# A change to a kernel

A Trainium2 kernel in raw Bass. Each change is traced through the code before it is run; then its result is given, and at the end why.

## The inputs

From the reference program:

~~~python
D_MODEL = 1024
BATCH = 1
SEQ = 512
DEPTH = 2
DEC_BATCH = 1
DEC_SEQ = 2048
PAST_LEN = 128
H_A = 6
HEAD_A = 64
A_W = H_A * HEAD_A
LORA_W = 64
LORA_A = 64
DECAY_SCALE = math.exp(-0.5)
H_B = 6
D_NOPE = 64
D_ROPE = 32
D_QK = D_NOPE + D_ROPE
D_V = 64
B_W = H_B * D_V
Q_RANK = 192
KV_RANK = 128
ROPE_THETA = 10000.0
Q_BLOCK = 128
C_GROUPS = 4
C_W = 256
C_GW = C_W // C_GROUPS
CHUNK = 128
D_MIX = A_W + B_W + C_W
CONV_W = 3
A_CONV_COLS = 3 * A_W + 2 * LORA_W + 2 * LORA_A
IN_COLS = A_CONV_COLS + A_W + Q_RANK + KV_RANK + D_ROPE + B_W + 3 * C_W
NORM_EPS = 1e-6
GN_EPS = 64e-5
kernel_name = "hybrid_rwkv7_mla_gmlp_encoder"
_drawn_inputs = setup_inputs
def setup_inputs(seed: int = 0) -> dict:
    key = jax.random.key(seed)
    ks = jax.random.split(key, 32)
    n = lambda i, shape: jax.random.normal(ks[i], shape, jnp.float32)
    D = D_MODEL
    conv_base = jnp.array([0.25, 1.0, 0.25], jnp.float32)[None, :, None]
    return {
        'x_prompt': n(0, (BATCH, SEQ, D)),
        'x_sample': n(1, (DEC_BATCH, DEC_SEQ, D)),
        'c_prompt': n(2, (BATCH, D)),
        'c_sample': n(3, (DEC_BATCH, D)),
        'norm_w': 1.0 + 0.02 * n(4, (DEPTH, D)),
        'ada_w': n(5, (DEPTH, D, 3 * D)) * (0.5 * D ** -0.5),
        'ada_b': 0.1 * n(6, (DEPTH, 3 * D)),
        'w_in': n(7, (DEPTH, D, IN_COLS)) * D ** -0.5,
        'conv_a': conv_base + 0.1 * n(8, (DEPTH, CONV_W, A_CONV_COLS)),
        'decay_w0': 0.5 * n(9, (DEPTH, 2, A_W)),
        'decay_up': n(10, (DEPTH, 2, LORA_W, A_W)) * (0.5 * LORA_W ** -0.5),
        'iclr_a0': 0.5 * n(11, (DEPTH, 2, A_W)),
        'iclr_up': n(12, (DEPTH, 2, LORA_A, A_W)) * (0.5 * LORA_A ** -0.5),
        'k_k': 0.85 + 0.05 * n(13, (DEPTH, A_W)),
        'k_a': 1.0 + 0.05 * n(14, (DEPTH, A_W)),
        'r_k': 0.1 * n(15, (DEPTH, H_A, HEAD_A)),
        'gn_w': 1.0 + 0.02 * n(16, (DEPTH, A_W)),
        'gn_b': 0.02 * n(17, (DEPTH, A_W)),
        'q_norm_w': 1.0 + 0.02 * n(18, (DEPTH, Q_RANK)),
        'w_uq': n(19, (DEPTH, Q_RANK, H_B * D_QK)) * Q_RANK ** -0.5,
        'kv_norm_w': 1.0 + 0.02 * n(20, (DEPTH, KV_RANK)),
        'w_ukv': n(21, (DEPTH, KV_RANK, H_B * (D_NOPE + D_V))) * KV_RANK ** -0.5,
        'qk_q_norm_w': 1.0 + 0.02 * n(22, (DEPTH, D_QK)),
        'qk_k_norm_w': 1.0 + 0.02 * n(23, (DEPTH, D_QK)),
        'sgu_ln_w': 1.0 + 0.02 * n(24, (DEPTH, C_W)),
        'sgu_ln_b': 0.02 * n(25, (DEPTH, C_W)),
        'w_s': n(26, (DEPTH, C_GROUPS, CHUNK, CHUNK)) * (0.5 * CHUNK ** -0.5),
        'b_s': 1.0 + 0.1 * n(27, (DEPTH, C_GROUPS, CHUNK)),
        'w_out': n(28, (DEPTH, D_MIX, D)) * D_MIX ** -0.5,
    }
def setup_inputs(seed=0):
    import zlib
    import numpy as np
    out = dict(_drawn_inputs(seed))
    spreads = {}
    factors = {'norm_w': 3.784,
     'decay_up': 3.206,
     'k_k': 200.0,
     'k_a': 3.819,
     'gn_w': 187.608,
     'gn_b': 190.743,
     'q_norm_w': 26.461,
     'w_uq': 3.477,
     'kv_norm_w': 29.683,
     'qk_q_norm_w': 29.965,
     'qk_k_norm_w': 27.729,
     'sgu_ln_w': 52.528,
     'sgu_ln_b': 48.112,
     'b_s': 12.842}
    for name, (base, spread) in spreads.items():
        noise = np.random.default_rng([zlib.crc32(name.encode()), seed]).standard_normal(out[name].shape)
        drawn = base * np.exp(spread * noise) if base else spread * noise
        out[name] = __import__('jax').numpy.asarray(drawn.astype(out[name].dtype))
    for name, factor in factors.items():
        out[name] = (out[name] * factor).astype(out[name].dtype)
    return out
~~~

## The kernel

This version passes the check below. Parts that the changes do not touch are left out, as marked.

~~~python
import itertools
import math
from contextlib import ExitStack, contextmanager
import numpy as np
import concourse.bass as bass
from concourse import mybir
F32 = mybir.dt.float32
ALU = mybir.AluOpType
ACT = mybir.ActivationFunctionType
AX = mybir.AxisListType
P = 128
D = 1024
# ... lines 13 to 15 left out
G = 512
NG = T // G
TPG = G // P
# ... lines 19 to 21 left out
BA = HA * DH // P
CH = 64
NCONV = 11
# ... lines 25 to 30 left out
Z_CQ, Z_CKV, Z_KR, Z_GB, Z_U, Z_V, Z_GC, WT = 0, 192, 320, 352, 736, 992, 1248, 1504
LEVELS = (2, 4, 8, 16, 32)
C_NORM, C_CONV, C_W0, C_A0, C_KK, C_KA, C_RK, C_GNW, C_GNB, C_QN, C_KVN, C_BS, C_ALL = np.cumsum(
# ... lines 34 to 63 left out
class Chain:
    def __init__(self, eng, sem):
        self.eng, self.sem, self.n = eng, sem, 0
    def link(self, ins):
        self.n += 1
        ins.then_inc(self.sem, 1)
        return self.n
    def wait(self, n=None):
        self.eng.wait_ge(self.sem, self.n if n is None else n)
def build(nc, d):
    ctx = ExitStack()
    with ctx:
# ... lines 76 to 79 left out
        col = sb("col", [P, C_ALL])
# ... lines 81 to 83 left out
        sems = dict(nc=nc, d=d, ps=ps, kc=kc, col=col, amod=amod, eps=eps, ident=ident)
# ... lines 85 to 113 left out
def modulation(l, wf, nc, d, ps, kc, col, amod, eps, ident):
    NW = 3 * D // 512
    with ExitStack() as ctx:
# ... lines 117 to 124 left out
        with stage(nc, "arrived weights silu made turned rows_s sent chain k0 k1 k2 k3 k4 k5 k6 k7") as (
# ... lines 126 to 139 left out
            def _(a):
                a.dma_start(col[:, :], d["cols"][bass.ds(l * P, P), :]).then_inc(arrived, 16)
# ... lines 142 to 158 left out
            def _(v):
# ... lines 160 to 167 left out
                for g in range(NG):
                    s = min(g, 1)
                    v.tensor_copy(amod[:, g, 1, :], mc[:, 0:8, s])
                    v.scalar_tensor_tensor(amod[:, g, 0, :], mc[:, 8:16, s], 1.0, col[:, C_NORM:C_NORM + 8],
                                           ALU.add, ALU.mult)
def feature_projection(l, wf, nc, d, ps, kc, col, amod, eps, ident):
# ... lines 174 to 279 left out
def token_projection(l, nc, d, ps, kc, col, amod, eps, ident):
    with ExitStack() as ctx:
# ... lines 282 to 288 left out
        zc = sb("zc", [P, NCONV, G + 2])
        cv = sb("cv", [P, NCONV, G])
# ... lines 291 to 295 left out
        kk = sb("kk", [P, BA, G])
# ... lines 297 to 304 left out
        pieces = [(j, c, min(c + 512, WT)) for j in range(TPG) for c in range(0, WT, 512)]
        for u in pieces:
            tiles.add(u, "act")
        uses = Uses(4, 4)
        for m in range(BA):
            uses.add(("kk", m), "act")
        for m in range(BA):
            uses.add(("bonus", m), "dve")
        for e in range(2):
            for m in range(BA):
                uses.add(("w", e, m), "act")
            for m in range(BA):
                uses.add(("a", e, m), "act")
        PT = len(pieces) // TPG
        def load_h(sp, j, g, loaded):
            sp.dma_start(hT[:, :, j * P:(j + 1) * P], d["ht"][:, bass.ds(g * G + j * P, P)].rearrange("(k p) t -> p k t", p=P)).then_inc(loaded, 16)
        with stage(nc, "up h_first chain") as (block, up, h_first, chain):
            @block.sync
            def _(sp):
                for j in range(TPG - 1):
                    load_h(sp, j, 0, h_first)
                sp.wait_ge(h_first, 16 * (TPG - 1))
                sp.dma_start(dup[:, 0, :], d["decay_up"][bass.ds(l * P, P), :]).then_inc(up, 16)
                sp.dma_start(dup[:, 1, :], d["iclr_up"][bass.ds(l * P, P), :]).then_inc(up, 16)
                sp.dma_start(wt[:, :, :], d["w_t"][:, bass.ds(l * KD, KD), :]).then_inc(up, 16)
                sp.wait_ge(up, 48)
            @block.vector
            def _(v):
                v.tensor_scalar(km[:, :], col[:, C_KA:C_KA + BA], -1.0, 1.0, ALU.mult, ALU.add).then_inc(chain, 1)
                for m in range(BA):
                    v.tensor_scalar(rkb[:, m, :], kc[:, K_BD:K_BD + P], col[:, C_RK + m:C_RK + m + 1], None,
                                    ALU.mult).then_inc(chain, 1)
        with nc.Fori(0, NG) as g:
            with stage(nc, "h_in h_next z_filled z_out piece_sent0 piece_sent1 piece_sent2 dir_sent z_in0 z_in1 z_in2 z_in3 ga_in edges first conv lora_in squares filled act_out dve_out keys scaled_out decayed inverse sent chain gated") as (
                    block, h_in, h_next, z_filled, z_out, piece_sent0, piece_sent1, piece_sent2, dir_sent, z_in0, z_in1, z_in2, z_in3, ga_in, edges, first, conv, lora_in, squares, filled, act_out, dve_out, keys, scaled_out, decayed, inverse, sent,
                    chain, gated):
                z_in = {(9, 11): z_in0, (3, 6): z_in1, (0, 3): z_in2, (6, 9): z_in3}
                piece_sent = (piece_sent0, piece_sent1, piece_sent2)
                @block.sync
                def _(sp):
                    for (m0, m1), arrived in z_in.items():
                        sp.dma_start(zc[:, m0:m1, :], d["zf"][m0 * P:m1 * P, bass.ds(g * G + 1, G + 2)].rearrange("(m p) t -> p m t", p=P)).then_inc(arrived, 16)
                    sp.dma_start(ga[:, :, :], d["zf"][NCONV * P:NFB * P, bass.ds(g * G + 2, G)].rearrange("(m p) t -> p m t", p=P)).then_inc(ga_in, 16)
                    load_h(sp, TPG - 1, g, h_in)
                    def store_direction(e):
                        sp.wait_ge(scaled_out, e + 1)
                        for m in range(BA):
                            sp.dma_start(d["sc"][(e * BA + m) * P:(e * BA + m + 1) * P, :, bass.ds(g * G, G)],
                                         sc[:, m, :, :]).then_inc(dir_sent, 16)
                        sp.dma_start(d["pe"][e * BA * P:(e + 1) * BA * P, bass.ds(g * NC8, NC8)].rearrange("(m p) t -> p m t", p=P),
                                     pes[e][:, :, :]).then_inc(dir_sent, 16)
                    for n, (j, c0, c1) in enumerate(pieces):
                        sp.wait_ge(z_out, n + 1)
                        sp.dma_start(d["zt"][bass.ds(g * G + j * P, P), c0:c1], st[:, n % NB, 0:c1 - c0]).then_inc(piece_sent[n % NB], 16)
                        if n % PT == PT - 1 and n // PT < TPG - 1:
                            load_h(sp, n // PT, (g + 1) % NG, h_next)
                        if n == 4:
                            sp.wait_ge(conv, NCONV)
                            sp.dma_start(d["sv"][:, bass.ds(g * G, G)].rearrange("(m p) t -> p m t", p=P), cv[:, 6:9, :]).then_inc(sent, 16)
                        if n == 5:
                            store_direction(0)
                    sp.wait_ge(gated, 2)
                    sp.dma_start(d["gn"][:, bass.ds(g * G, G)].rearrange("(m p) t -> p m t", p=P), ga[:, :, :]).then_inc(sent, 16)
                    sp.dma_start(d["bn"][:, bass.ds(g * G, G)].rearrange("(m p) t -> p m t", p=P), zc[:, 8:11, 0:G]).then_inc(sent, 16)
                    store_direction(1)
                    for i in range(NB):
                        sp.wait_ge(piece_sent[i], 16 * len(range(i, len(pieces), NB)))
                    sp.wait_ge(sent, 16 * 3)
                    sp.wait_ge(h_next, 16 * (TPG - 1))
                    sp.wait_ge(dir_sent, 16 * 8)
                @block.scalar
                def _(a):
                    def empty(n0, n1):
                        for n in range(n0, n1):
                            j, c0, c1 = pieces[n]
                            if n >= NB:
                                a.wait_ge(piece_sent[n % NB], 16 * (n // NB))
                            a.wait_ge(z_filled, n + 1)
                            a.activation(st[:, n % NB, 0:c1 - c0], ps[:, tiles.bank(pieces[n]), 0:c1 - c0], ACT.Copy).then_inc(z_out, 1)
                    for n, (m0, m1) in enumerate(z_in):
                        a.wait_ge(edges, 2 * n + 2)
                        for m in range(m0, m1):
                            a.activation(cv[:, m, :], zc[:, m, 0:G], ACT.Copy,
# ... lines 388 to 394 stand in the diff
                        a.wait_ge(filled, uses.ready(("kk", m)))
# ... lines 396 to 401 stand in the diff
                            empty(5, 6)
                            a.wait_ge(decayed, 1)
                        for m in range(BA):
                            a.wait_ge(filled, uses.ready(("w", e, m)))
                            a.activation(sg[:, m, :], ps[:, uses.bank(("w", e, m)), :], ACT.Sigmoid,
                                         bias=col[:, C_W0 + e * BA + m:C_W0 + e * BA + m + 1]).then_inc(act_out, 1)
                        if e:
                            empty(6, 8)
                            a.wait_ge(scaled_out, 1)
                        for m in range(BA):
                            a.wait_ge(filled, uses.ready(("a", e, m)))
                            a.activation(aa[:, m, :], ps[:, uses.bank(("a", e, m)), :], ACT.Sigmoid,
                                         bias=col[:, C_A0 + e * BA + m:C_A0 + e * BA + m + 1]).then_inc(act_out, 1)
                        if e == 0:
                            empty(4, 5)
                        a.wait_ge(decayed, 1 + e)
                        at = 1 if e == 0 else 0
                        a.activation(pw[:, :, :, at:at + CH], ip[:, :, :].rearrange("p m (c t) -> p m c t", t=CH), ACT.Exp,
                                     scale=-DECAY).then_inc(inverse, 1)
                        a.activation(ip[:, :, :], ip[:, :, :], ACT.Exp, scale=DECAY).then_inc(inverse, 1)
                    empty(8, len(pieces))
                @block.tensor
                def _(pe):
                    def project(n0, n1):
                        for n in range(n0, n1):
                            j, c0, c1 = pieces[n]
                            if n >= 4:
                                pe.wait_ge(z_out, n - 3)
                            for k in range(KD):
                                last = pe.matmul(ps[:, tiles.bank(pieces[n]), 0:c1 - c0], hT[:, k, j * P:(j + 1) * P], wt[:, k, c0:c1],
                                                 start=(k == 0), stop=(k == KD - 1))
                            last.then_inc(z_filled, 1)
                    def lora(kind, e):
                        n = "wa".index(kind)
                        for m in range(BA):
                            u = (kind, e, m)
                            f = uses.former(u)
                            pe.wait_ge(act_out if f[0] == "act" else dve_out, f[1])
                            pe.matmul(ps[:, uses.bank(u), :], dup[DH * e:DH * e + DH, n, m * P:(m + 1) * P],
                                      cv[DH * e:DH * e + DH, 9 + n, :], start=True, stop=True).then_inc(filled, 1)
                    project(0, 3)
                    pe.wait_ge(squares, 1)
                    for m in range(BA):
                        pe.matmul(ps[:, uses.bank(("kk", m)), :], kc[:, K_BD:K_BD + P], tmp[:, m, :],
                                  start=True, stop=True).then_inc(filled, 1)
                    project(3, 4)
                    for m in range(BA):
                        u = ("bonus", m)
# ... lines 450 to 468 stand in the diff
                    v.tensor_copy(halo[:, :], kc[:, K_HALO:K_HALO + 2 * NG].rearrange("p (g s) -> p g s", s=2)[:, bass.ds(g, 1), :].rearrange("p g s -> p (g s)")).then_inc(chain, 1)
                    ch.n += 1
                    ch.wait()
                    for (m0, m1), arrived in z_in.items():
# ... lines 473 to 480 stand in the diff
                        ch.wait()
                        v.scalar_tensor_tensor(cv[:, m, :], zc[:, m, 2:G + 2],
# ... lines 483 to 494 stand in the diff
                    for m in range(BA):
                        v.wait_ge(filled, uses.ready(("bonus", m)))
                        v.tensor_tensor(zc[:, 8 + m, 0:G], ps[:, uses.bank(("bonus", m)), :], cv[:, 6 + m, :], ALU.mult).then_inc(dve_out, 1)
                    ch.wait()
                    ch.link(v.reciprocal(tmp[:, :, :], tmp[:, :, :]))
                    ch.wait()
                    ch.link(v.tensor_tensor(kk[:, :, :], kk[:, :, :], tmp[:, :, :], ALU.mult))
                    rst = kc[:, K_RST:K_RST + G]
                    for e in range(2):
                        at, before = (1, 0) if e == 0 else (0, 1)
                        one = 0 if e == 0 else CH
                        v.wait_ge(act_out, uses.emptied(("w", e, BA - 1))[1])
                        pe_ = pes[e]
                        v.memset(pw[:, :, :, one:one + 1], 1.0)
                        if e:
                            v.wait_ge(scaled_out, 1)
                        for m in range(BA):
                            o, i = ip[:, m, :], sg[:, m, :]
                            if e:
                                o, i = ip[:, m, ::-1], sg[:, m, ::-1]
                            last = v.tensor_tensor_scan(o, rst, i, 0.0, ALU.mult, ALU.add)
                        last.then_inc(decayed, 1)
                        v.wait_ge(inverse, 1 + 2 * e)
                        now = pw[:, :, :, at:at + CH]
                        prev = pw[:, :, :, before:before + CH]
                        if e:
                            v.wait_ge(dir_sent, 16 * 4)
                        c4 = lambda x: x.rearrange("p m (c t) -> p m c t", t=CH)
                        ch.link(v.tensor_tensor(c4(sc[:, :, 1, :]), c4(r), now, ALU.mult))
                        ch.link(v.tensor_tensor(c4(sc[:, :, 0, :]), c4(kk[:, :, :]), prev, ALU.mult))
                        end = CH if e == 0 else 0
                        ch.link(v.tensor_copy(pe_[:, :, :], pw[:, :, :, end:end + 1].rearrange("p m c t -> p m (c t)")))
                        v.wait_ge(act_out, uses.emptied(("a", e, BA - 1))[1])
                        ch.link(v.tensor_tensor(tmp[:, :, :], aa[:, :, :], kk[:, :, :], ALU.mult))
                        ch.wait()
                        v.wait_ge(inverse, 2 + 2 * e)
                        ch.link(v.tensor_tensor(sc[:, :, 2, :], tmp[:, :, :], ip[:, :, :], ALU.mult))
                        for m in range(BA):
                            ch.link(v.tensor_scalar(aa[:, m, :], aa[:, m, :], col[:, C_KA + m:C_KA + m + 1], km[:, m:m + 1], ALU.mult, ALU.add))
                        ch.wait()
                        ch.link(v.tensor_tensor(aa[:, :, :], aa[:, :, :], k, ALU.mult))
                        ch.wait()
                        v.tensor_tensor(sc[:, :, 3, :], aa[:, :, :], ip[:, :, :], ALU.mult).then_inc(scaled_out, 1)
                        if e == 0:
                            v.wait_ge(gated, 1)
                            for m in range(BA):
                                ch.link(v.scalar_tensor_tensor(zc[:, 8 + m, 0:G], zc[:, 8 + m, 0:G], col[:, C_GNB + m:C_GNB + m + 1], zc[:, m, 0:G], ALU.add, ALU.mult))
                                last = v.tensor_scalar(ga[:, m, :], zc[:, m, 0:G], col[:, C_GNW + m:C_GNW + m + 1], None, ALU.mult)
                            last.then_inc(gated, 1)
def rwkv_scan(l, nc, d, ps, kc, col, amod, eps, ident):
    HD = HA // 2
    NH2 = 2 * HB
    QS = range(2)
    with ExitStack() as ctx:
        def sb(name, shape):
            return ctx.enter_context(nc.sbuf_tensor("scan_" + name, shape, F32))
        def each(name, shape):
            return [[sb(f"{name}{q}{e}", shape) for e in range(2)] for q in QS]
        src = each("src", [P, BA, 4, P])
        vf = each("vf", [P, BA, P])
        pend = each("pend", [P, BA, 2])
        tok = each("tok", [P, BA, 4, P])
        mats = each("mats", [P, HA, 4, P])
        u0 = each("u0", [P, BA, P])
        w1 = each("w1", [P, BA, P])
        U = each("U", [P, BA, P])
        pm = [sb(f"pm{e}", [P, 2, BA, P]) for e in range(2)]
        X = [[sb(f"X{e}{o}", [P, HD, P]) for o in range(2)] for e in range(2)]
        XT = [[sb(f"XT{e}{o}", [P, HD, P]) for o in range(2)] for e in range(2)]
        Y = [[sb(f"Y{e}{o}", [P, HD, P]) for o in range(2)] for e in range(2)]
        LT = [[sb(f"LT{e}{o}", [P, HD, P]) for o in range(2)] for e in range(2)]
        S = [[sb(f"S{e}{n}", [P, BA, P]) for n in range(4)] for e in range(2)]
        keep = sb("keep", [P, 2])
        out = [sb(f"out{e}", [P, HA * DH]) for e in range(2)]
        wuq = sb("wuq", [P, 2, HB * DQK])
        wkv = sb("wkv", [P, HB * (DN + DV)])
        wn = sb("wn", [P, NH2, DQK])
        zb = sb("zb", [P, 2, Z_GB])
        rope = sb("rope", [P, 2, DR])
        ss = sb("ss", [P, 2, 2, 2])
# ... lines 575 to 630 left out
        def scan(order, heads, tiles, tile, in_body):
# ... lines 632 to 635 left out
            with stage(nc, "in00 in01 in10 in11 z_in0 z_in1 filled act_out dve_out inverse0 pend_m masked kept o_sent0 o_sent1 chain "
# ... lines 637 to 640 left out
                z_in = (z_in0, z_in1)
# ... lines 642 to 650 left out
                def _(sp):
                    def load(q):
# ... lines 653 to 657 left out
                        sp.dma_start(zb[:, q % 2, :], d["zt"][bass.ds(tile(q, 0) * P, P), 0:Z_GB]).then_inc(z_in[q % 2], 16)
                        sp.dma_start(rope[:, q % 2, :], d["rope"][bass.ds(tile(q, 0) * P, P), :]).then_inc(z_in[q % 2], 16)
# ... lines 660 to 717 left out
                def _(a):
                    squares = work[:, 0:QR + KVR]
                    def c_squares(q):
                        a.wait_ge(z_in[q % 2], 32)
# ... lines 722 to 773 left out
                def _(v):
                    ch = Chain(v, chain)
                    if in_body:
                        ch.link(v.tensor_copy(keep[:, :], kc[:, K_KEEP:K_KEEP + NT].rearrange("p (i e) -> p i e", e=2)[:, bass.ds(i, 1), :].rearrange("p i e -> p (i e)")))
                        ch.wait()
                        for e in range(2):
                            v.tensor_scalar(S[e][0][:, :, :], S[e][0][:, :, :], keep[:, e:e + 1], None, ALU.mult).then_inc(kept, 1)
                    def c_scale(q):
                        v.wait_ge(z_in[q % 2], 32)
# ... lines 783 to 785 left out
                    def rotate(q):
                        v.wait_ge(roots, 2 * q + 2)
                        ch.link(v.tensor_tensor(qk[:, :, :], qk[:, :, :], sn[:, 0, :].unsqueeze(2).to_broadcast([P, NH2, DQK]), ALU.mult))
                        ch.wait()
                        ch.link(v.tensor_tensor(qk[:, :, :], qk[:, :, :], wn[:, :, :], ALU.mult))
                        ch.wait()
# ... lines 792 to 794 left out
                        for n, (x, y) in enumerate(((x1, cos), (x2, sin), (x2, cos), (x1, sin))):
                            ch.link(v.tensor_tensor(rt[:, n, :, :], x, y, ALU.mult))
                        ch.wait()
# ... lines 798 to 800 left out
                    for u in order:
# ... lines 802 to 812 left out
                        elif name == "L":
# ... lines 814 to 820 left out
                            ch.link(v.tensor_tensor(XT[e][o][:, :, :], mats[q % 2][e][:, o:HA:2, 0, :], mxt, ALU.mult))
                            wait_for(v, *u)
                            ch.link(v.tensor_tensor(X[e][o][:, :, :], X[e][o][:, :, :], idb, ALU.add))
                            ch.wait(ch.n - 1)
# ... lines 825 to 840 left out
                        elif name == "S":
# ... lines 842 to 848 left out
                            ch.link(v.tensor_tensor(new, b[:, 0:BA * P], old, ALU.add))
                            ch.wait()
                            v.tensor_tensor(new, new, pm[e][:, c ^ e, :, :].rearrange("p m t -> p (m t)"), ALU.mult).then_inc(dve_out, 1)
                        elif name == "C":
                            v.tensor_scalar(cT[:, 0, :], b[:, 0:P], col[:, C_QN:C_QN + 1], None, ALU.mult)
                            v.tensor_scalar(cT[0:QR - P, 1, :], b[0:QR - P, P:2 * P], col[0:QR - P, C_QN + 1:C_QN + 2], None, ALU.mult)
                            v.tensor_scalar(cT[:, 2, :], b[:, 2 * P:3 * P], col[:, C_KVN:C_KVN + 1], None, ALU.mult).then_inc(dve_out, 1)
# ... lines 856 to 988 left out
def mla_attention(l, nc, d, ps, kc, col, amod, eps, ident):
# ... lines 990 to 1130 left out
def out_projection(l, nc, d, ps, kc, col, amod, eps, ident):
# ... lines 1132 to 1134 left out
    with ExitStack() as ctx:
# ... lines 1136 to 1166 left out
        def gated(order, starts, ends, group):
# ... lines 1168 to 1171 left out
            with stage(nc, "in0 in1 in2 in3 gate_in gates silu yb_s filled act_out dve_out stats rsv lnd yc_s mean cent squared vars rsn ya_s added chain sent") as (
# ... lines 1173 to 1245 left out
                def _(v):
                    ch = Chain(v, chain)
                    heads = lambda t: t.rearrange("p (h f) -> p h f", f=DH)
                    def statistics(j):
                        v.wait_ge(arrived[j % TPG], 80)
                        ch.link(v.bn_stats(st[:, j % TPG, 0:6], z[j % TPG][:, V_:V_ + CW]))
                        ch.wait()
                        v.bn_aggr(st[:, j % TPG, 6:8], st[:, j % TPG, 0:6]).then_inc(stats, 1)
                        ch.link(v.tensor_tensor(oa[j % TPG][:, 0, :], oa[j % TPG][:, 0, :], oa[j % TPG][:, 1, :], ALU.add))
                        ch.wait()
                        ch.link(v.tensor_reduce(sm[:, j % TPG, 0, :], heads(oa[j % TPG][:, 0, :]), AX.X, ALU.add))
                        ch.wait()
                        ch.link(v.tensor_scalar(sm[:, j % TPG, 1, :], sm[:, j % TPG, 0, :], 1.0 / DH, None, ALU.mult))
                        ch.wait()
                        v.tensor_tensor(heads(oa[j % TPG][:, 0, :]), heads(oa[j % TPG][:, 0, :]), sm[:, j % TPG, 1, :].unsqueeze(2).to_broadcast([P, HA, DH]), ALU.subtract).then_inc(cent, 1)
                    def gate_b_norm_v(j):
# ... lines 1262 to 1265 left out
                        ch.link(v.tensor_scalar(vn, vn, st[:, j % TPG, 6:7], rv[:, 1, j % TPG:j % TPG + 1], ALU.subtract, ALU.mult))
                        ch.wait()
                        ch.link(v.tensor_tensor(vn, vn, ln[:, 0, :], ALU.mult))
                        ch.wait()
# ... lines 1270 to 1273 left out
                    def gate_c(j):
# ... lines 1275 to 1277 left out
                        ch.link(v.tensor_tensor(t.rearrange("p (g c) -> p g c", c=CGW), ps[:, uses.bank(u), 0:CW].rearrange("p (g c) -> p g c", c=CGW),
                                                col[:, C_BS:C_BS + CG].unsqueeze(2).to_broadcast([P, CG, CGW]), ALU.add))
                        ch.wait()
# ... lines 1281 to 1286 left out
                    def turn_a(j):
                        u = ("ya", j)
                        v.wait_ge(filled, uses.ready(u))
                        ch.link(v.tensor_tensor(yT[j][:, 0:BA, :], ps[:, uses.bank(u), 0:BA * P].rearrange("p (m t) -> p m t", t=P), gn[:, :, j * P:(j + 1) * P], ALU.mult))
                        ch.wait()
# ... lines 1292 to 1382 left out
def kernel(**i):
# ... lines 1384 to 1393 left out
    col = np.concatenate([cols(a["norm_w"]), cols(a["conv_a"]), cols(a["decay_w0"]),
# ... lines 1395 to 1399 left out
    arrays = {
        "x": np.concatenate([a["x_prompt"][0], a["x_sample"][0]], axis=0),
        "c": np.stack([a["c_prompt"][0], a["c_sample"][0]]).reshape(2, KD, P).transpose(2, 1, 0),
        "consts": consts, "rope": rope, "cols": col.reshape(L * P, C_ALL), "rows": rows,
# ... lines 1404 to 1424 left out
~~~

## The check

Each version is built for the chip and then run in the instruction-level simulator with its race detector on. The run must end, and the outputs must be finite and agree with the reference within bounds. A version can fail by a data race, a semaphore race, a deadlock, NaN or inf, wrong values, a read of memory that it has not written, or a refusal by the build. The simulator fills memory that was never written with NaN and refuses most reads of bytes that still belong to an earlier tile.

## Change 1, to the kernel above

~~~diff
--- before.py
+++ after.py
@@ -388,7 +388,7 @@
                                          scale=col[:, C_CONV + m:C_CONV + m + 1]).then_inc(first, 1)
                     a.wait_ge(conv, 1)
                     a.activation(cv[:, 9, :], cv[:, 9, :], ACT.Tanh).then_inc(lora_in, 1)
-                    a.wait_ge(keys, 1)
+                    a.wait_ge(keys, BA)
                     a.activation(tmp[:, :, :], kk[:, :, :], ACT.Square).then_inc(squares, 1)
                     empty(0, 3)
                     for m in range(BA):
@@ -396,6 +396,7 @@
                         a.activation(tmp[:, m, :], ps[:, uses.bank(("kk", m)), :], ACT.Sqrt).then_inc(act_out, 1)
                     empty(3, 4)
                     a.wait_ge(ga_in, 16)
+                    a.wait_ge(conv, 8)
                     a.activation(zc[:, 0:3, 0:G], ga[:, :, :], ACT.Silu).then_inc(gated, 1)
                     for e in range(2):
                         if e:
@@ -450,19 +451,21 @@
                         f = uses.former(u)
                         if f:
                             pe.wait_ge(act_out, f[1])
+                        if m == 0:
+                            pe.wait_ge(keys, BA + 1)
                         pe.matmul(ps[:, uses.bank(u), :], rkb[:, m, :], zc[:, 3 + m, 0:G], start=True, stop=True).then_inc(filled, 1)
-                    project(4, 5)
                     pe.wait_ge(lora_in, 1)
                     pe.wait_ge(conv, 2)
                     lora("w", 0)
+                    project(4, 5)
+                    lora("a", 0)
                     project(5, 6)
-                    lora("a", 0)
-                    project(6, 7)
                     lora("w", 1)
-                    project(7, 9)
+                    project(6, 8)
                     lora("a", 1)
+                    project(8, TPG * PT - PT)
                     pe.wait_ge(h_in, 16)
-                    project(9, len(pieces))
+                    project(TPG * PT - PT, len(pieces))
                 @block.vector
                 def _(v):
                     ch = Chain(v, chain)
@@ -473,8 +476,16 @@
                         v.wait_ge(arrived, 16)
                         v.tensor_scalar(zc[:, m0:m1, 0:1], zc[:, m0:m1, 0:1], halo[:, 0:1], None, ALU.mult).then_inc(edges, 1)
                         v.tensor_scalar(zc[:, m0:m1, G + 1:G + 2], zc[:, m0:m1, G + 1:G + 2], halo[:, 1:2], None, ALU.mult).then_inc(edges, 1)
+                    v.wait_ge(edges, 2 * len(z_in))
+                    r, k, val = cv[:, 0:3, :], cv[:, 3:6, :], cv[:, 6:9, :]
                     for n, m in enumerate(m for m0, m1 in z_in for m in range(m0, m1)):
-                        v.wait_ge(edges, 2 * len(z_in))
+                        if m == 0:
+                            v.wait_ge(conv, 5)
+                            for b in range(BA):
+                                v.tensor_scalar(kk[:, b, :], cv[:, 3 + b, :], col[:, C_KK + b:C_KK + b + 1], None, ALU.mult).then_inc(keys, 1)
+                        if m == 6:
+                            v.wait_ge(conv, 8)
+                            v.tensor_tensor(zc[:, 3:6, 0:G], r, k, ALU.mult).then_inc(keys, 1)
                         v.wait_ge(first, 1 + n)
                         ch.link(v.scalar_tensor_tensor(cv[:, m, :], zc[:, m, 1:G + 1], col[:, C_CONV + NCONV + m:C_CONV + NCONV + m + 1],
                                                        cv[:, m, :], ALU.mult, ALU.add))
@@ -483,12 +494,6 @@
                                                col[:, C_CONV + 2 * NCONV + m:C_CONV + 2 * NCONV + m + 1],
                                                cv[:, m, :], ALU.mult, ALU.add).then_inc(conv, 1)
                     v.wait_ge(conv, 11)
-                    r, k, val = cv[:, 0:3, :], cv[:, 3:6, :], cv[:, 6:9, :]
-                    for m in range(BA):
-                        last = v.tensor_scalar(kk[:, m, :], cv[:, 3 + m, :], col[:, C_KK + m:C_KK + m + 1], None, ALU.mult)
-                        ch.link(last)
-                    ch.wait()
-                    v.tensor_tensor(zc[:, 3:6, 0:G], r, k, ALU.mult).then_inc(keys, 1)
                     for m in range(BA):
                         v.wait_ge(act_out, m + 1)
                         ch.link(v.tensor_scalar(tmp[:, m, :], tmp[:, m, :], 1e-12, None, ALU.max))
~~~

### Trace

1. The diff, hunk by hunk:
   - ACT: `a.wait_ge(keys, 1)` becomes `keys, BA`, guarding the Square of `kk` into `tmp`.
   - ACT: a new `a.wait_ge(conv, 8)` stands before Silu writes `zc[:, 0:3, 0:G]`.
   - PE: a new wait on `keys, BA + 1` at the first bonus matmul. `lora("w", 0)` goes ahead of `project(4, 5)`, `lora("a", 0)` ahead of `project(5, 6)`, and the later projects split as 6-8, 8-9, 9-12.
   - DVE: the `edges` wait leaves the loop, and `r, k, val` are defined before it. At `m == 0` there are three `kk` products, each incrementing `keys`. At `m == 6` the `r*k` product goes into `zc[:, 3:6, 0:G]`.
   - DVE: the old block after `conv` 11 is removed, with its `ch.link` calls and its `ch.wait()`.

2. Numbers. `BA` = 6*64/128 = 3, `TPG` = 4, and `WT` = 1504 gives 3 pieces per j, so there are 12 pieces and `PT` = 3. `TPG * PT - PT` = 9. The projects cover 0-3, 3-4, 4-5, 5-6, 6-8, 8-9, 9-12: each piece once and in order. Pieces 9 to 11 are j = 3, the slice loaded under `h_in`, whose wait still precedes them.

3. The `z_in` order gives m = 9, 10, 3, 4, 5, 0, 1, 2, 6, 7, 8 for n = 0..10. `conv` reaches 5 after m = 5, 8 after m = 2 and 11 after m = 8. Thus `m == 0` is n = 5 and `m == 6` is n = 8, and both new waits ask for values already issued on DVE. Neither can block on later work.

4. Are the inputs of `kk` final? The products read `cv[:, 3:6, :]`, whose second conv step increments `conv` to 3, 4 and 5. `v.wait_ge(conv, 5)` covers all three completions. ACT's first write of those columns lies behind `first` 5, which DVE waited for before these steps.

5. Is overwriting `zc[:, 3:6, 0:G]` early safe? Its readers are the ACT copies (`first` 3 to 5) and the two DVE conv steps of m = 3, 4, 5. The chain waits cover the first steps and `conv` 8 covers the second. `edges` 8 covers the edge scaling. The inputs `r` (m = 0..2) and `k` are covered by `conv` 8. The remaining conv steps, m = 6, 7, 8, touch only rows 6 to 8 of `zc` and `cv`.

6. Do the waits on `keys` mean what they need? Increments 1 to 3 come from the `kk` products and 4 from the `r*k` product, all on DVE. The Trainium skill's PSUM page calls the VectorE queue strict FIFO, and its VectorE page has a next operation held behind the pipeline only in stated cases. Could the fourth completion stand in for the third? Between them DVE executes `wait_ge(conv, 8)` and three chained conv pairs. The chain wait at m = 0 counts only chain links, but its link is a DVE instruction issued after the three products, so it covers them too. For the adjacent three, each increments on its own completion on one in-order engine, so the value 3 needs all three. The fourth product is issued after `conv` 8, long behind them in the same FIFO.

7. ACT Square reads all of `kk` after `keys` 3. The old count was one increment behind a chain wait, and the new count equals the three products. `tmp` has no earlier accessor in this stage; the squares precede the PE kk matmuls through `squares`.

8. The removed `ch.wait()` also ordered `kk` before its later in-place multiply on DVE. Is that lost? DVE waits for `act_out` 1 to 3 (Sqrt), Sqrt waits for `filled`, PE waits for `squares`, and Square waits for `keys` 3. Both the `kk` writes and ACT's read of `kk` therefore finish before the multiply. The chain runs through real completions.

9. What else hung on `keys` after `conv` 11?
   - Silu writes `zc[:, 0:3, 0:G]`. The DVE readers m = 0, 1, 2 end at `conv` 8, which the new wait supplies. It reads `ga` behind `ga_in`.
   - PE bonus reads `zc[:, 3:6]`; `squares` no longer implies the product, and `keys` 4 does. Bonus matmuls 1 and 2 follow the same wait.
   - DVE's bonus result goes into `zc[:, 8:11]` and reads `cv[:, 6:9]`. The kept `v.wait_ge(conv, 11)` covers both.
   - SP's `sv` store waits for `conv` 11 itself.
   - The lora matmuls read `cv` 9 and 10 behind `lora_in` 1 and `conv` 2, still ahead of the first lora call.

10. PSUM for the reordered PE work. `Uses(4, 4)` was filled in the order kk, bonus, w0, a0, w1, a1, and the PE keeps that order, so the `filled` counts match `ready`. With four rotating banks, w0,0 follows kk2 (ACT), w0,1 follows bonus0 (DVE), w0,2 follows bonus1, and a0,0 follows bonus2. Each passes through `former(u)` with the matching semaphore. Projects count on `z_filled`, a separate semaphore. The constructor and the `tiles` line are left out; the rotation, and the separate banks for `tiles`, are read from the arguments and from the `z_out, n - 3` guard.

11. Deadlock, run by hand.
    - PE does 0-2, then waits for `squares`, which needs only `keys` 3 and ACT's first copies. ACT then empties 0-2 (`z_filled` 3) and does Sqrt; PE does 3 and bonus.
    - w0,1 needs `dve_out` 1: DVE needs `conv` 11, `act_out` 3 and bonus `filled`, and what these need of PE is all earlier on PE. Project 4 needs `z_out` 1.
    - ACT: `empty(3, 4)`, Silu after `conv` 8, w0. a0 needs project 4 passed, then `empty(4, 5)` needs `z_filled` 5, already issued.
    - `decayed` 1 needs DVE after w0. `empty(5, 6)` needs project 5, which needs `z_out` 2.
    - w1 sits behind project 5. `empty(6, 8)` needs `z_filled` 8; projects 6 and 7 need `z_out` 3 and 4. Slot reuse needs earlier pieces sent, and SP sends 3 and 4 before any `scaled_out` wait.
    - SP at n = 5 waits for `scaled_out` 1, which needs a0, `inverse` 2 and the e = 0 chain, none behind piece 8.
    - a1 sits behind project 7 only. Project 8 needs `z_out` 5, and 9 to 11 need `z_out` 6 to 8 and `h_in`. `empty(8, 12)` ends it. No cycle is found.

12. SP reloads `hT` slice j after `z_out` 3, 6 and 9, which imply those matmuls finished. The move of projects does not weaken this.

13. Operand rules: the DVE products are SBUF to SBUF on all partitions, and the names `r`, `k` and `val` are bound before use. Loop variable `b` clashes with nothing printed.

14. The riskiest new accesses are the early write of `zc[:, 3:6, 0:G]`, closed by `v.wait_ge(conv, 8)` and `pe.wait_ge(keys, BA + 1)`, and the Silu overwrite, closed by `a.wait_ge(conv, 8)`. The remaining doubt is how the race detector counts three unlinked increments. The forecast is a pass.

Verdict before the run: it passes the check (chance of passing: 92 in 100).

### Result

The version passed the check.

## Why change 1 passed

A near version failed with a data race:

~~~text
RaceCondition: Single-core race (core 0)
WRITE(prep_zc) without proper synchronization with prior op READ(prep_zc) which is DVE instruction #151, but this WRITE is only synchronized with DVE instructions through #150.
[cut]
~~~

From that version to this one:

~~~diff
--- before.py
+++ after.py
@@ -397,4 +397,5 @@
                     empty(3, 4)
                     a.wait_ge(ga_in, 16)
+                    a.wait_ge(conv, 8)
                     a.activation(zc[:, 0:3, 0:G], ga[:, :, :], ACT.Silu).then_inc(gated, 1)
                     for e in range(2):
~~~

The weakest place is the Silu that overwrites `zc[:, 0:3, 0:G]`. On DVE the `kk` products now run at `m == 0`, ahead of the conv steps for m = 0, 1, 2, which still read those rows of `zc`. In the kernel before the change, `keys` came after `v.wait_ge(conv, 11)`, so ACT's `a.wait_ge(keys, 1)` also covered these reads. Now `a.wait_ge(keys, BA)` reaches back only to the third `kk` product, behind `v.wait_ge(conv, 5)`.

`a.wait_ge(conv, 8)` restores the order. The order of `z_in` is 9, 10, 3, 4, 5, 0, 1, 2, 6, 7, 8, so the eighth `conv` increment belongs to m = 2, and each second step sits behind its first through `ch.wait()`.

The near version lacks only that line. Its message says the write to `prep_zc` is ordered with DVE through #150 but not with the read #151. Likely #150 is the last `kk` product and #151 the first conv step of m = 0; the message does not name them. The deciding rule, that a wait orders only what precedes the increment it meets, is borne out by the message and the code.

The trace in hindsight. The forecast was right. Step 9 decided it: it lists what hung on the old `keys` and closes the Silu overwrite with `conv` 8, the line the near version lacks. Step 3's counts recompute to 5, 8 and 11, and step 10's bank predecessors recompute too. Steps 10 and 11 rested on left-out lines: the constructor of `Uses`, the `tiles` line and the value of `NB`. The pass settles, for the checker, the doubt in step 14 about three unlinked `keys` increments, and the search for a cycle in step 11; it settles nothing about the chip.

To carry over. When a producer's increment is moved earlier in its queue, list every access on other engines that the old, later increment also covered, such as the overwrite of a reused buffer, and find for each a wait whose count reaches the last reader and writer before an overwrite, or the last writer before a read; in PSUM, it must also reach the other engine's last access, read or write, to the same bank and quadrant.
